# A change to a kernel

A Trainium2 kernel in raw Bass. Each change is traced through the code before it is run; then its result is given, and at the end why.

## The inputs

From the reference program:

~~~python
D_MODEL = 2048
BATCH = 1
SEQ = 512
DEPTH = 1
DEC_BATCH = 8
DEC_SEQ = 4
PAST_LEN = 4096
PAGE_SIZE = 128
HEAD_DIM = 128
N_META = 16
H_ATT = D_MODEL // 256
H_CONV = D_MODEL // 512
H_MLSTM = D_MODEL // 512
D_ATT = H_ATT * HEAD_DIM
D_CONV = H_CONV * HEAD_DIM
D_MLSTM = H_MLSTM * HEAD_DIM
D_MIX = D_ATT + D_CONV + D_MLSTM
CONV_WIDTH = 3
D_FF = 4 * D_MODEL
Q_BLOCK = 128
CHUNK = 128
D_IN = 3 * D_ATT + 3 * D_CONV + 4 * D_MLSTM + 2 * H_MLSTM
ALPHA = (2 * DEPTH) ** 0.25
BETA_INIT = (8 * DEPTH) ** -0.25
SB_SCALE = HEAD_DIM ** -0.5
SB_BIAS_INIT = -6.0
MLSTM_K_SCALE = HEAD_DIM ** -0.5
LN_EPS = 1e-5
RMS_EPS = 1e-6
kernel_name = 'hymba_sb_conv_mlstm_step'
_drawn_inputs = setup_inputs
def setup_inputs(seed: int = 0) -> dict:
    key = jax.random.key(seed)
    ks = jax.random.split(key, 23)
    f32 = jnp.float32
    n_pages = PAST_LEN // PAGE_SIZE
    n_phys = (DEC_BATCH * n_pages * 5) // 4
    def nrm(k, shape, scale=1.0):
        return jax.random.normal(k, shape, f32) * scale
    page_table = jax.random.permutation(ks[4], n_phys)[: DEC_BATCH * n_pages]
    page_table = page_table.reshape(DEC_BATCH, n_pages).astype(jnp.int32)
    return {
        'x_prompt': nrm(ks[0], (BATCH, SEQ, D_MODEL)),
        'x_sample': nrm(ks[1], (DEC_BATCH, DEC_SEQ, D_MODEL)),
        'cache_k': nrm(ks[2], (DEPTH, n_phys, PAGE_SIZE, H_ATT, HEAD_DIM)),
        'cache_v': nrm(ks[3], (DEPTH, n_phys, PAGE_SIZE, H_ATT, HEAD_DIM)),
        'page_table': page_table,
        'state_conv': nrm(ks[5], (DEPTH, DEC_BATCH, CONV_WIDTH - 1, D_CONV)),
        'state_C': nrm(ks[6], (DEPTH, DEC_BATCH, H_MLSTM, HEAD_DIM, HEAD_DIM), 0.1),
        'state_n': nrm(ks[7], (DEPTH, DEC_BATCH, H_MLSTM, HEAD_DIM), 0.1),
        'state_m': nrm(ks[8], (DEPTH, DEC_BATCH, H_MLSTM)),
        'meta_tokens': nrm(ks[9], (N_META, D_MODEL)),
        'w_in': nrm(ks[10], (DEPTH, D_MODEL, D_IN), D_MODEL ** -0.5),
        'sb_bias': SB_BIAS_INIT + nrm(ks[22], (DEPTH, H_ATT), 0.1),
        'conv_w': nrm(ks[11], (DEPTH, CONV_WIDTH, D_CONV), CONV_WIDTH ** -0.5),
        'b_i': nrm(ks[12], (DEPTH, H_MLSTM), 0.1),
        'b_f': 3.0 + nrm(ks[13], (DEPTH, H_MLSTM), 0.5),
        'g_mix': 1.0 + nrm(ks[14], (DEPTH, D_MIX), 0.05),
        'w_out': nrm(ks[15], (DEPTH, D_MIX, D_MODEL), BETA_INIT * D_MIX ** -0.5),
        'ln1_g': 1.0 + nrm(ks[16], (DEPTH, D_MODEL), 0.05),
        'ln1_b': nrm(ks[17], (DEPTH, D_MODEL), 0.02),
        'w_up': nrm(ks[18], (DEPTH, D_MODEL, D_FF), D_MODEL ** -0.5),
        'w_down': nrm(ks[19], (DEPTH, D_FF, D_MODEL), BETA_INIT * D_FF ** -0.5),
        'ln2_g': 1.0 + nrm(ks[20], (DEPTH, D_MODEL), 0.05),
        'ln2_b': nrm(ks[21], (DEPTH, D_MODEL), 0.02),
    }
def setup_inputs(seed=0):
    import zlib
    import numpy as np
    out = dict(_drawn_inputs(seed))
    spreads = {}
    factors = {'ln1_b': 2.687, 'ln2_b': 2.772}
    for name, (base, spread) in spreads.items():
        noise = np.random.default_rng([zlib.crc32(name.encode()), seed]).standard_normal(out[name].shape)
        drawn = base * np.exp(spread * noise) if base else spread * noise
        out[name] = __import__('jax').numpy.asarray(drawn.astype(out[name].dtype))
    for name, factor in factors.items():
        out[name] = (out[name] * factor).astype(out[name].dtype)
    return out
~~~

## The kernel

This version passes the check below. Parts that the changes do not touch are left out, as marked.

~~~python
import math
from contextlib import ExitStack
import concourse.bass as bass
from concourse import mybir
F32 = mybir.dt.float32
F32R = mybir.dt.float32r
I32 = mybir.dt.int32
ALU = mybir.AluOpType
ACT = mybir.ActivationFunctionType
P = 128
D = 2048
KT = D // P
KH = KT // 2
NMETA, SEQ = 16, 512
# ... lines 15 to 21 left out
TM = T - NMETA
HALF_M = TM // 2
# ... lines 24 to 38 left out
class Chain:
    def __init__(self, eng, sem, base=0):
        self.eng, self.sem, self.base, self.n = eng, sem, base, 0
    def __call__(self, ins):
        self.n += 1
        ins.then_inc(self.sem, 1)
        self.eng.wait_ge(self.sem, self.base + self.n)
    def restart(self, base):
        self.base, self.n = base, 0
# ... lines 48 to 103 left out
def phase_project(nc, dram, keep):
    ident, qs, o_dec = (keep[x] for x in ("ident", "qs", "o_dec"))
    base = keep["base"]
    keep["prj_sems"] = []
    RAW, WH, STAGE = 3, 3, 3
    XT = 4 * NTT
    with ExitStack() as ctx:
        def sb(name, shape, dt=F32):
            return ctx.enter_context(nc.sbuf_tensor("prj_" + name, shape, dt))
        def sem(name):
            keep["prj_sems"].append(nc.alloc_semaphore("prj_" + name))
            return keep["prj_sems"][-1]
# ... lines 116 to 147 left out
        S = ps("S", [P, 2, 512])
        O, X = ps("O", [P, 512]), ps("X", [P, 512])
        BANKS = [G[:, i, :] for i in range(4)] + [S[:, 0, :], S[:, 1, :], O[:, :], X[:, :]]
        x_in = [sem(f"x_in{i}") for i in range(NTT)]
        raw_full = [sem(f"raw_full{i}") for i in range(RAW)]
        stored = [sem(f"stored{i}") for i in range(STAGE)]
        k_in = [sem(f"k_in{i}") for i in range(2)]
        v_in = [sem(f"v_in{i}") for i in range(VR)]
        (x_ps, xh_done, xl_done, scratch_out, hi_done, lo_done, unit0_done, chunk_done, evac_done, consts, small_in, pages_in,
         table_in, kt_done, q_done, qk_done, p_done, dve, a_done, aT_ps, aT_done, av_done, o_copied, oT_ps,
         o_taken, gate_in, gate_dve, gate_act, gate_ps, gate_out, att_in) = (sem(x) for x in (
# ... lines 159 to 161 left out
        v_in += [sem(f"v_last{i}") for i in range(EXTRA)]
# ... lines 163 to 169 left out
        def is_stored(eng, u):
            eng.wait_ge(stored[place(u) % STAGE], 16 * (place(u) // STAGE + 1))
        w_in = dram["w_in"][0].rearrange("(k p) n -> p k n", p=P)
        def load_w(eng, n):
            if n >= RAW:
                eng.wait_ge(lo_done, n - RAW + 1)
# ... lines 176 to 183 left out
            eng.dma_start(out, src).then_inc(raw_full[n % RAW], 16)
# ... lines 185 to 321 left out
        def _(pe):
# ... lines 323 to 349 left out
            def chunk(n):
                pe.wait_ge(lo_done, n + 1)
# ... lines 352 to 434 left out
        def _(ac):
            A = nc.scalar.activation
            def high(n):
                ac.wait_ge(raw_full[n % RAW], 16 * (n // RAW + 1))
                if n >= WH:
                    ac.wait_ge(chunk_done, n - WH + 1)
                A(wh[n % WH][:, :, :], raw[n % RAW][:, :, :], ACT.Copy).then_inc(hi_done, 1)
# ... lines 442 to 451 left out
            def evac(u):
# ... lines 453 to 456 left out
                at = half_columns(u, 0).start
# ... lines 458 to 544 left out
        def _(dv):
# ... lines 546 to 550 left out
            def low(n):
                dv.wait_ge(hi_done, n + 1)
                V.tensor_tensor(wl[n % WH][:, :, :], raw[n % RAW][:, :, :], wh[n % WH][:, :, :].bitcast(F32),
                                ALU.subtract).then_inc(lo_done, 1)
# ... lines 555 to 645 left out
def phase_mix(nc, dram, keep, rest):
# ... lines 647 to 649 left out
    with ExitStack() as ctx:
        def sb(name, shape, dt=F32):
            return ctx.enter_context(nc.sbuf_tensor("mix_" + name, shape, dt))
        def sem(name):
            return ctx.enter_context(nc.semaphore("mix_" + name))
# ... lines 655 to 715 left out
        att_in = [sem(f"att_in{i}") for i in range(2)]
        cnv_in = [sem(f"cnv_in{i}") for i in range(2)]
        c0_in = [sem(f"c0_in{i}") for i in range(2)]
        kv_out = [sem(f"kv_out{i}") for i in range(2)]
        mls_in = [sem(f"mls_in{i}") for i in range(2)]
        (small_in, state_in, consts, w_in, state_ps, state_taken, cols_taken, rows_in, kvT_done, kv_act, s_done, p_done, a_done,
# ... lines 722 to 724 left out
         norm_done, w_hi0) = (sem(x) for x in (
# ... lines 726 to 740 left out
        def _(sp):
# ... lines 742 to 770 left out
            rows = dram["gate_scratch"]
            for m in range(HM):
                sp.dma_start(m_row[:, m, :], every_partition(rows[m, 0:T], T)).then_inc(rows_in, 16)
                sp.dma_start(sbc[:, m, :], every_partition(rows[m, T:T + NS], NS)).then_inc(rows_in, 16)
# ... lines 775 to 1352 left out
def phase_out(nc, dram, keep, big):
# ... lines 1354 to 1356 left out
    with ExitStack() as ctx:
# ... lines 1358 to 1370 left out
        def sem(name):
            return ctx.enter_context(nc.semaphore("out_" + name))
# ... lines 1373 to 1384 left out
        raw_full = [sem(f"raw_full{i}") for i in range(2)]
        xr_in = [sem(f"xr_in{i}") for i in range(2)]
        (hi_done, lo_done, unit_done, y_done, consts, small_in,
         hh_done, hl_done, total_done, shift_done, c_done, c2_done, c2_ps, sd1_done,
         x1_done, acc_done, stat_done, sub_done, mul_done, bc_ps, norm_done, dve) = (sem(x) for x in (
# ... lines 1390 to 1395 left out
        def _(sp):
            w_out = dram["w_out"][0].rearrange("(k p) n -> p k n", p=P)
            w_up = dram["w_up"][0].rearrange("(k p) n -> p k n", p=P)
            def load_w(n):
                src, u = (w_out, n % KT) if n < NPASS else (w_up, n - NPASS)
                for i, ks in enumerate(HALF_K):
                    sp.wait_ge(lo_done, 2 * (n - 2) + i + 1)
                    sp.dma_start(raw[n % 2][:, ks, :], src[:, ks, u * P:(u + 1) * P]).then_inc(raw_full[n % 2], 16)
            def load_x(j):
                c, u = divmod(j, KT)
                if j >= 2:
                    sp.wait_ge(y_done, j - 1)
                at = NMETA + c * HALF_M
                sp.dma_start(xr[j % 2][:, :, :], dram["x_scratch"][:, :, u:u + 1, at:at + HALF_M].rearrange("c p a t -> p (c a) t"))\
                    .then_inc(xr_in[j % 2], 16)
            for i in range(2):
                sp.sem_inc(raw_full[i], 32)
# ... lines 1413 to 1421 left out
            for i in range(2):
                sp.wait_ge(raw_full[i], 32 * (KT + 2))
        @block.gpsimd
        def _(po):
            G_ = nc.gpsimd
            G_.memset(eps[:, 1:2], LN_EPS).then_inc(consts, 1)
            for c, cols in enumerate(HALVES):
                for n in range(KT - 1):
                    po.wait_ge(y_done, KT * c + n + 1)
# ... lines 1431 to 1439 left out
        def _(pe):
# ... lines 1441 to 1445 left out
            def unit(j):
                c = j // KT
                pe.wait_ge(lo_done, 2 * (j + 1))
                if j >= 2:
                    pe.wait_ge(y_done, j - 1)
# ... lines 1451 to 1466 left out
            def mean(c):
# ... lines 1468 to 1470 left out
                pe.wait_ge(y_done, KT * (c + 1))
# ... lines 1472 to 1477 left out
            pe.wait_ge(lo_done, 2)
# ... lines 1479 to 1495 left out
            for m in range(2):
                pe.wait_ge(lo_done, 2 * (NPASS + m + 1))
# ... lines 1498 to 1512 left out
        def _(ac):
            A = nc.scalar.activation
            def split_part(n, i):
                if i == 0:
                    ac.wait_ge(raw_full[n % 2], 32 * (n // 2 + 1))
# ... lines 1518 to 1523 left out
            def high(h, c):
                A(cell(xh, h, c), hT[:, h, HALVES[c]], ACT.Copy).then_inc(hh_done, 1)
# ... lines 1526 to 1579 left out
            ac.wait_ge(raw_full[0], 32 * (KT + 2))
# ... lines 1581 to 1583 left out
        def _(dv):
            V = nc.vector
            step = Chain(dv, dve)
            def split_part(n, i):
                dv.wait_ge(hi_done, 2 * n + i + 1)
                V.tensor_tensor(pieces_l[n % 2][i], raw[n % 2][:, HALF_K[i], :], pieces_h[n % 2][i].bitcast(F32), ALU.subtract)\
                    .then_inc(lo_done, 1)
# ... lines 1591 to 1596 left out
            def residual(j):
# ... lines 1598 to 1602 left out
                V.scalar_tensor_tensor(out, xr[j % 2][:, 1, :], ALPHA, out, ALU.mult, ALU.add).then_inc(y_done, 1)
            def from_centre(n, c):
# ... lines 1605 to 1607 left out
                dv.wait_ge(y_done, KT * c + n + 1)
# ... lines 1609 to 1638 left out
            dv.sem_inc(lo_done, 2)
# ... lines 1640 to 1696 left out
            V.tensor_tensor(ring_l[0], raw[0][:, HALF_K[0], :], ring_h[0].bitcast(F32), ALU.subtract).then_inc(lo_done, 1)
CH = 6
NBLK = DFF // (2 * P)
NUP = NBLK - 2
NCHK = NUP // CH
NPAIR = KT // 2
def phase_ff(nc, dram, keep, big):
    xh, xl, raw, ring_h, ring_l, y, G = (big[x] for x in ("xh", "xl", "raw", "ring_h", "ring_l", "y", "G"))
    ident, base, region = keep["ident"], keep["base"], big["at"]
# ... lines 1706 to 1709 left out
    BY_FREE = (0, 2, 1, 3)
# ... lines 1711 to 1714 left out
    W = HALF_M
    Q = [raw[i // 2][:, KH * (i % 2):KH * (i % 2) + KH, :] for i in range(4)]
    all_raw = keep["raw"][:, :, :, :].rearrange("p a k n -> p (a k n)")
    with ExitStack() as ctx:
        def sem(name):
            return ctx.enter_context(nc.semaphore("ff_" + name))
# ... lines 1721 to 1727 left out
        NT, WIDE = 4, 512
        def over(name, shape, at, dt=F32):
# ... lines 1730 to 1738 left out
        SUMS = ("T1", "T3", "T2", "T4")
        COMBOS = 7
        PLACE = (6, 3, 4, 2, 0, 1, 5)
        made = [base[:, KT * T - 4 * W:KT * T + 4 * W], over("made1", [P, 8 * W], U_AT)[:, :]]
        split = [[base[:, (2 * i + j) * COMBOS * W:(2 * i + j + 1) * COMBOS * W] for j in range(2)] for i in range(2)]
        SLOT = 4 * CH * W
        NSLOTS = 20
        window = over("window", [P, NSLOTS, CH, W], region, F32R)
        AHEAD = NSLOTS - 2 * COMBOS
        last_at = 2 * COMBOS * (NCHK - 1)
        spare_at, fourth_at, after_at = (region + at % NSLOTS * SLOT for at in (last_at - AHEAD, last_at, last_at + 4))
        gain, offset = (over(f"vec{i}", [P, D], spare_at + 4 * i * D)[:, :] for i in range(2))
        gain_s, offset_s, rows, out_s = (over(f"sample{i}", [P, WIDE], spare_at + 8 * D + 4 * i * WIDE)[:, :] for i in range(4))
        ident_a, select, part_sum, mv, mv_s, eps = (
            over(x, [P, n], spare_at + 8 * D + 16 * WIDE + 4 * at)[:, :]
            for x, n, at in (("ident_a", P, 0), ("select", P, P), ("part_sum", 96, 2 * P), ("mv", 8, 3 * P), ("mv_s", 8, 3 * P + 8), ("eps", 1, 3 * P + 16)))
        stats, stats_s = (over(x, [P, 4, 6], spare_at + 8 * D + 16 * WIDE + 4 * at) for x, at in (("stats", 3 * P + 32), ("stats_s", 3 * P + 64)))
        uh_end, ul_end = (over(f"u{x}_end", [P, FB, TM], spare_at + 26624 + 4 * i * FB * TM, F32R)[:, :, :] for i, x in enumerate("hl"))
        out = [over(f"out{t}", [P, D], after_at + 4 * t * D)[:, :] for t in range(NT)]
        fourth_h, fourth_l = (over(f"fourth_{i}", [P, KH, P], fourth_at + 4 * i * KH * P, F32R)[:, :, :] for i in range(2))
        X = [[G[2 * i + d // 2][:, d % 2, :] for d in range(DOWN)] for i in range(2)]
        SAMPLE = MEAN = X[1][3]
        QUARTERS = [slice(WIDE * d, WIDE * (d + 1)) for d in range(DOWN)]
        DVE_AT = {x: n + 1 for n, x in enumerate(
            ("moments s", "square s", "moments 0", "centre 0", "scale s", "gain s", "out s", "out 0", "moments 1", "centre 1",
             "out 1", "moments 2", "centre 2", "out 2", "moments 3", "centre 3.0", "centre 3.1", "centre 3.2", "centre 3.3",
             "out 3.0", "out 3.1", "out 3.2", "out 3.3"))}
        ACT_AT = {x: n + 1 for n, x in enumerate(
            ("ident_a", "select", "rows", "sd s", "sd 0", "norm s", "sd 1", "sd 2", "sd 3"))}
        PE_AT = {"rows": 1, "mean": 2, "var": 3}
        POOL_AT = {"eps": 1, "half 0": 2, "half 1": 3, "part_sum": 4}
# ... lines 1770 to 1775 stand in the diff
         sums_made, combo_hi, combo_lo, y_out, small_in, sample_ps, end_act, end_dve, end_pool, dve, stored, third_made, first_made,
         made_here) = (
            sem(x) for x in ("hi_done lo_done up_done sum_done copied added relu_done positive uh_done low_done down_ps y_done turned "
                             "sums_made combo_hi combo_lo y_out small_in sample_ps end_act end_dve end_pool dve stored third_made first_made made_here".split()))
        block = ctx.enter_context(nc.Block())
        HALVES = [slice(0, HALF_M), slice(HALF_M, TM)]
        NLOW, NSPILL = 17, 4
        FIRST_ADDS = KT
        def part(slot, kp):
            h, c = divmod(slot, 2)
            return y[:, KH * h + 2 * kp:KH * h + 2 * kp + 2, HALVES[c]]
        def pair(x, i, kp):
            return x[i][:, 2 * kp:2 * kp + 2, :]
        def first_tile(t):
            return (t + KH) % KT
        def last_raw(d):
            return flat(Q[LAST_FREE[d]]).rearrange("p (k n) -> p k n", k=FB)
        def tokens(t):
            return slice(P * t, P * (t + 1))
        def base_of(g):
            return FIRST + UP * g
        def product_at(g, n):
            return DOWN + UP * g + n + 1
        def sums_of(g):
            return 4 * g
        def five_at(g, role):
            v = g - NUP
            return (6, v) if role == 3 else (2 * role + v % 2, v // 2)
        def in_halves(g, role):
            return role in (1, 2) and (g - NUP) % 2 == 1
        def weights_of(g, role):
            return Q[role] if g < NUP else ROLE[role][(g - NUP) % 2]
        def weights_in(g, role):
            if g < NUP:
                return raw_full[role], 16 * (g + 2)
            place, times = five_at(g, role)
            return five_full[place], (32 if in_halves(g, role) else 16) * (times + 1)
        def ring(x, n, wide):
            return x[n % RING] if wide else x[n % RING][:, 0:CH, :].rearrange("p (a b) n -> p a (b n)", a=3)
# ... lines 1815 to 1818 left out
        def block_u(b, k, c):
            at = 4 + 2 * (1 - k) + c
            return made[half_of(b)][:, at * W:(at + 1) * W]
# ... lines 1822 to 1825 left out
        def sum_of(b, name):
            at = SUMS.index(name)
            return made[half_of(b)][:, at * W:(at + 1) * W]
        def combos(b):
            return made[half_of(b)][:, 0:COMBOS * W]
        def banks_of(g):
            return [G[2 * ((g + 1) % 2) + i // 2][:, i % 2, 0:W] for i in range(4)]
# ... lines 1833 to 1838 stand in the diff
            w_down = dram["w_down"][0].rearrange("(b p) n -> p b n", p=P)
            w_pairs = dram["w_down"][0].rearrange("(b h p) n -> p h b n", h=2, p=P)
            def load_up(q, b):
                sp.dma_start(Q[q], w_up[:, KH * (q % 2):KH * (q % 2) + KH, (FB * b + q // 2) * P:(FB * b + q // 2 + 1) * P])\
                    .then_inc(raw_full[q], 16)
            def load_down(q, b, t):
                sp.dma_start(flat(Q[q]).rearrange("p (k n) -> p k n", k=FB), w_down[:, FB * b:FB * (b + 1), t * P:(t + 4) * P])\
                    .then_inc(raw_full[q], 16)
            def load_role(g, role):
                if g < NUP:
                    load_up(role, block_of(g))
                    return
                chunk, p = divmod(g - NUP, NPAIR)
                k0, cols = 1 + CH * chunk, slice((2 * p + role // 2) * P, (2 * p + role // 2 + 1) * P)
                landed, to = five_full[five_at(g, role)[0]], weights_of(g, role)
                if in_halves(g, role):
                    for i in range(2):
                        sp.dma_start(to[:, :, P * i:P * (i + 1)], w_pairs[:, role % 2, k0 + i:k0 + CH:2, cols]).then_inc(landed, 16)
                else:
                    sp.dma_start(to.rearrange("p a (b n) -> p (a b) n", n=P), w_pairs[:, role % 2, k0:k0 + CH, cols]).then_inc(landed, 16)
            def spill(b):
                i = half_of(b)
                chunk, k = divmod(b - 1, CH)
                sp.wait_ge(combo_lo, b)
# ... lines 1863 to 1872 stand in the diff
                sp.dma_start(y[:, 2 * p:2 * p + 2, :], dram["y_scratch"][:, 2 * p:2 * p + 2, :]).then_inc(y_in[p % 2], 16)
# ... lines 1874 to 1930 stand in the diff
            load_role(g + 2, 1)
            for v in range(NVISIT - 1):
                g = NUP + v
                chunk, p = divmod(v, NPAIR)
                more, border = chunk < NCHK - 1, p == NPAIR - 1
                if v > 0:
                    for role, n in ((0, 4), (2, 5), (1, 6)):
                        sp.wait_ge(lo_done, base_of(g - 1) + n + 1)
                        load_role(g + 1, role)
                early = AHEAD // 2
# ... lines 1941 to 1961 stand in the diff
                if v < NPAIR - 2:
                    if v == 1:
                        sp.wait_ge(spilled[1], 16 * NUP)
                    refill_y(v + 2)
                if v == NVISIT - NPAIR + 1:
                    sp.wait_ge(up_done, product_at(NGRP - NPAIR - 1, 6))
# ... lines 1968 to 1973 left out
            for d, ready in enumerate((base_of(NGRP - 2) + 7, base_of(NGRP - 1) + 5, base_of(NGRP - 1) + 5, base_of(NGRP - 1) + 6)):
                sp.wait_ge(lo_done, ready)
# ... lines 1976 to 1988 left out
            for q in range(4):
                sp.wait_ge(raw_full[q], 16 * NBLK)
            sp.wait_ge(stored, 16 * (DOWN + NT - 1 + DOWN))
        @block.tensor
        def _(pe):
# ... lines 1994 to 1998 left out
            def up_plain():
                for n, q in enumerate(BY_FREE):
                    pe.wait_ge(lo_done, n + 1)
# ... lines 2002 to 2006 left out
                    last.then_inc(up_done, 1)
            def down_first():
                for d in range(DOWN):
                    n = DOWN + d
                    pe.wait_ge(lo_done, n + 1)
# ... lines 2012 to 2014 left out
                    for i in range(4):
                        t = 4 * d + i
                        if t >= 2:
                            pe.wait_ge(y_done, t - 1)
                        else:
                            pe.wait_ge(copied, t + 1)
                        for c, cols in enumerate(HALVES):
# ... lines 2022 to 2025 left out
            def seven(g):
                banks, wide = banks_of(g), g < NUP
                v = g - NUP
                for n, (role, x) in enumerate(PRODUCTS):
                    pe.wait_ge(lo_done, base_of(g) + n + 1)
                    if n == 0:
                        if g == 0:
                            pe.wait_ge(copied, 4)
                        elif g == 1:
                            pe.wait_ge(y_done, FIRST_ADDS)
                        elif g < NUP + 2:
                            pe.wait_ge(added, 3 * (g - 1))
                            pe.wait_ge(copied, 4 + 4 * (g - 1))
                        else:
                            pe.wait_ge(y_done, y_adds(v - 1))
                    elif wide and n in (3, 5, 6):
                        pe.wait_ge(copied, 4 + 4 * g + {3: 1, 5: 3, 6: 4}[n])
                    elif n in (3, 5, 6):
                        pe.wait_ge(y_done, y_adds(v) + {3: 1, 5: 4, 6: 5}[n])
                    if wide:
                        hi, lo, nk = HI[x], LO[x], KH
# ... lines 2047 to 2053 stand in the diff
                    w_hi, w_lo = (x[(base_of(g) + n) % RING] for x in (ring_h, ring_l))
                    for k in range(nk):
                        last = third(banks[BANK_OF[n]], w_hi[:, k, :], w_lo[:, k, :], hi[:, k, :], lo[:, k, :],
                                     n in OPENS and k == 0, k == nk - 1, onto=n not in OPENS)
                    last.then_inc(up_done, 1)
            def samples():
                pe.wait_ge(relu_done, NBLK)
                for d in range(DOWN):
                    pe.wait_ge(raw_full[LAST_FREE[d]], 16 * NBLK)
                pe.wait_ge(y_done, y_adds(NVISIT))
# ... lines 2064 to 2073 left out
            def down_last(base):
# ... lines 2075 to 2077 left out
                for t in range(NT):
                    if t >= 2:
                        pe.wait_ge(end_dve, DVE_AT[f"centre {t - 2}"])
                    for d in range(DOWN):
                        if t == 0:
                            pe.wait_ge(lo_done, base + d + 1)
# ... lines 2084 to 2094 left out
                        if t == 0 and d == 2:
                            pe.wait_ge(end_act, ACT_AT["rows"])
# ... lines 2097 to 2108 left out
        def _(ac):
            A = nc.scalar.activation
            def high(n, src, wide=True):
                if n >= FIRST + RING:
                    ac.wait_ge(up_done, n - FIRST - RING + DOWN + 1)
                elif n >= DOWN + RING:
                    ac.wait_ge(down_ps, 4 * (n - DOWN - RING + 1))
                elif n >= RING:
                    ac.wait_ge(up_done, n - RING + 1)
                A(ring(ring_h, n, wide), src, ACT.Copy).then_inc(hi_done, 1)
            def take(m, out):
                A(two(out), G[m][:, :, 0:HALF_M], ACT.Copy).then_inc(copied, 1)
            def turn_high(x, kp, made, times):
                ac.wait_ge(made, times)
                A(pair(HI, x, kp), pair(WHOLE, x, kp), ACT.Copy).then_inc(turned, 1)
# ... lines 2124 to 2126 left out
            for n in range(1, 3):
                high(n, Q[BY_FREE[n]])
            ac.wait_ge(relu_done, 1)
            A(uh[:, :, :], u2, ACT.Copy).then_inc(uh_done, 1)
            for kp in range(4):
                turn_high(T3, kp, third_made, kp + 1)
                turn_high(T2, kp, made_here, 2 * kp + 1)
                turn_high(T4, kp, made_here, 2 * kp + 2)
                n = 3 + kp
                if n >= 4:
                    ac.wait_ge(raw_full[BY_FREE[n % 4]], 16)
                high(n, Q[BY_FREE[n % 4]])
            ac.wait_ge(up_done, DOWN)
# ... lines 2140 to 2149 stand in the diff
                else:
                    ac.wait_ge(sum_done, sums_of(g) + {3: 2, 4: 3, 5: 1, 6: 4}[n])
                high(base_of(g) + n, weights_of(g, PRODUCTS[n][0]), g < NUP)
            def copy(out, bank, g, n):
                ac.wait_ge(up_done, product_at(g, n))
                A(out, bank, ACT.Copy).then_inc(copied, 1)
            def next_high(g, n):
                if g + 1 < NGRP:
                    high_of(g + 1, n)
                else:
                    ac.wait_ge(raw_full[LAST_FREE[n]], 16 * NBLK)
                    ac.wait_ge(lo_done, base_of(NGRP - 1) + 7)
                    high(base_of(NGRP) + n, Q[LAST_FREE[n]])
# ... lines 2163 to 2167 left out
            def combos_high(b):
                i = half_of(b)
                ac.wait_ge(sums_made, 4 * b)
                if b <= 2:
                    ac.wait_ge(y_out, 16 * NSPILL)
                else:
                    ac.wait_ge(spilled[i], 32 * ((b - 1) // 2))
# ... lines 2175 to 2195 left out
            for v in range(NVISIT):
# ... lines 2197 to 2201 left out
                if v == NVISIT - NPAIR + 1:
                    ac.wait_ge(up_done, product_at(NGRP - NPAIR - 1, 6))
# ... lines 2204 to 2208 left out
            ac.wait_ge(raw_full[LAST_FREE[3]], 16 * NBLK)
            A(fourth_h, Q[LAST_FREE[3]], ACT.Copy).then_inc(hi_done, 1)
# ... lines 2211 to 2215 left out
            ac.wait_ge(sample_ps, PE_AT["rows"])
            A(rows, SAMPLE, ACT.Copy).then_inc(end_act, 1)
# ... lines 2218 to 2225 left out
            A(out_s, rows, ACT.Identity, scale=mv_s[:, 4:5], bias=mv_s[:, 5:6]).then_inc(end_act, 1)
            for t in range(1, NT):
                deviation(t)
        @block.vector
        def _(dv):
            V = nc.vector
            def low(n, src, wide=True):
                dv.wait_ge(hi_done, n + 1)
                V.tensor_tensor(ring(ring_l, n, wide), src, ring(ring_h, n, wide).bitcast(F32), ALU.subtract).then_inc(lo_done, 1)
            def relu_square(x):
# ... lines 2236 to 2241 stand in the diff
                V.tensor_tensor(out, in0, in1, op).then_inc(sum_done, 1)
            def accumulate(out, in1):
                V.tensor_tensor(out, out, in1, ALU.add).then_inc(added, 1)
            def make(x, in0, in1, op, kp):
                V.tensor_tensor(pair(WHOLE, x, kp), in0, in1, op).then_inc(made_here, 1)
            def turn_low(x, kp, n):
                dv.wait_ge(turned, n)
                V.tensor_tensor(pair(LO, x, kp), pair(WHOLE, x, kp), pair(HI, x, kp).bitcast(F32), ALU.subtract).then_inc(low_done, 1)
            def first_low(kp):
                turn_low(T1, kp, 13 + kp)
            def low_of(g, n):
                low(base_of(g) + n, weights_of(g, PRODUCTS[n][0]), g < NUP)
            def next_low(g, n):
                if g + 1 < NGRP:
                    low_of(g + 1, n)
                else:
                    low(base_of(NGRP) + n, Q[LAST_FREE[n]])
# ... lines 2259 to 2262 left out
            def third_sum(g):
                dv.wait_ge(sum_done, sums_of(g) + 1)
                dv.wait_ge(lo_done, base_of(g) + 2)
# ... lines 2266 to 2271 left out
            dv.sem_inc(lo_done, 1)
            dv.wait_ge(copied, 2)
            relu_square(u2)
            low(1, Q[BY_FREE[1]])
            dv.wait_ge(uh_done, 1)
            V.tensor_tensor(ul[:, :, :], u2, uh[:, :, :].bitcast(F32), ALU.subtract).then_inc(low_done, 1)
            low(2, Q[BY_FREE[2]])
            for kp in range(4):
                third, second = (pair(WHOLE, x, kp) for x in (T3, T2))
                dv.wait_ge(third_made, kp + 1)
                make(T2, third, part(0, kp), ALU.add, kp)
                dv.wait_ge(made_here, 2 * kp + 1)
                make(T4, part(2, kp), second, ALU.subtract, kp)
                turn_low(T3, kp, 3 * kp + 1)
                dv.wait_ge(made_here, 2 * kp + 2)
# ... lines 2287 to 2305 stand in the diff
            def last_add(g):
                dv.wait_ge(up_done, product_at(g, 6))
                dv.wait_ge(copied, 4 + 4 * g + 3)
                accumulate(block_u(block_of(g), 0, 1), banks_of(g)[2])
            second_sum(0)
            for g in range(NUP):
# ... lines 2312 to 2320 left out
                dv.wait_ge(up_done, product_at(g, 2))
# ... lines 2322 to 2328 left out
                dv.wait_ge(up_done, product_at(g, 5))
# ... lines 2330 to 2334 left out
            def to_y(out, src):
                V.scalar_tensor_tensor(out, src, 1.0 / ALPHA, out, ALU.mult, ALU.add).then_inc(y_done, 1)
            def last_to_y(g):
                v = g - NUP
                dv.wait_ge(up_done, product_at(g, 6))
                dv.wait_ge(y_done, y_adds(v) + 4)
                to_y(y[:, 2 * (v % NPAIR), HALVES[1]], banks_of(g)[2])
            for v in range(NVISIT):
# ... lines 2343 to 2351 left out
                dv.wait_ge(up_done, product_at(g, 0))
# ... lines 2353 to 2356 left out
                dv.wait_ge(up_done, product_at(g, 1))
                to_y(y[:, right, HALVES[0]], banks[3])
                low_of(g, 4)
                dv.wait_ge(up_done, product_at(g, 2))
                dv.wait_ge(y_done, y_adds(v) + 1)
                to_y(y[:, left, HALVES[0]], banks[1])
                low_of(g, 5)
                dv.wait_ge(up_done, product_at(g, 3))
                to_y(y[:, left, HALVES[1]], banks[0])
                low_of(g, 6)
                dv.wait_ge(up_done, product_at(g, 4))
# ... lines 2368 to 2373 left out
                dv.wait_ge(up_done, product_at(g, 5))
                dv.wait_ge(y_done, y_adds(v) + 5)
# ... lines 2376 to 2381 left out
            V.tensor_tensor(fourth_l, Q[LAST_FREE[3]], fourth_h.bitcast(F32), ALU.subtract).then_inc(lo_done, 1)
# ... lines 2383 to 2409 left out
            dv.wait_ge(end_act, ACT_AT["rows"])
# ... lines 2411 to 2438 left out
            for d, cols in enumerate(QUARTERS):
# ... lines 2440 to 2442 left out
            for d, cols in enumerate(QUARTERS):
# ... lines 2444 to 2446 left out
        def _(po):
# ... lines 2448 to 2450 left out
            for kp in range(4):
                G_.tensor_tensor(pair(WHOLE, T3, kp), part(3, kp), part(1, kp), ALU.subtract).then_inc(third_made, 1)
            po.wait_ge(up_done, DOWN)
            for kp in range(4):
                G_.tensor_tensor(pair(WHOLE, T1, kp), part(1, kp), part(0, kp), ALU.subtract).then_inc(first_made, 1)
            for b in range(1, NUP + 1):
                po.wait_ge(relu_done, b + 1)
                if b == 1:
                    po.wait_ge(y_out, 16 * NSPILL)
                elif b > 2:
                    po.wait_ge(combo_lo, b - 2)
                made_sum(sum_of(b, "T3"), block_u(b, 1, 1), block_u(b, 0, 1), ALU.subtract)
                made_sum(sum_of(b, "T1"), block_u(b, 0, 1), block_u(b, 0, 0), ALU.subtract)
                po.wait_ge(sums_made, 4 * b - 3)
# ... lines 2465 to 2470 stand in the diff
                G_.tensor_tensor(part_sum[:, NS * i:NS * (i + 1)], ident[:, 2 * NS * i:2 * NS * i + NS], ident[:, 2 * NS * i + NS:2 * NS * (i + 1)],
                                 ALU.add).then_inc(end_pool, 1)
            po.wait_ge(end_pool, POOL_AT["half 1"])
            G_.tensor_tensor(part_sum[:, 2 * NS:3 * NS], part_sum[:, 0:NS], part_sum[:, NS:2 * NS], ALU.add).then_inc(end_pool, 1)
def phase_mlp(nc, dram, keep):
    with ExitStack() as ctx:
# ... lines 2477 to 2479 left out
        for n, name in (("ring_h", "wh"), ("ring_l", "wl")):
            two_slots, third = keep[name + "0"], ctx.enter_context(nc.sbuf_tensor(f"big_{name}2", [P, KH, P], F32R))
            big[n] = [two_slots[:, 0:KH, :], two_slots[:, KH:KT, :], third[:, :, :]]
        big["at"] = -(-nc.sbuf_base // 32) * 32
        for n, j in (("h", 0), ("l", 1)):
            tiles = [nc.alloc_sbuf_tensor_at(f"big_x{n}{i}", [P, KH, HALF_M], F32R, offset=big["at"] + (at + j) * COMBO)[:, :, :]
                     for i, at in enumerate(COMBO_AT)]
# ... lines 2487 to 2502 left out
        base = sb("base", [P, KT * T + 2 * TM])
# ... lines 2504 to 2527 left out
def kernel(**inputs):
# ... lines 2529 to 2532 left out
    arrays, dram = {}, {}
# ... lines 2534 to 2536 left out
        dram[name] = nc.dram_tensor("in_" + name, a.shape, mybir.dt.from_np(a.dtype), kind="ExternalInput").ap()
    for name, shape in _OUTS:
        dram[name] = nc.dram_tensor("out_" + name, shape, F32, kind="ExternalOutput").ap()
    dram["x_scratch"] = nc.dram_tensor("x_scratch", (2, P, KT, T), F32, kind="Internal").ap()
    dram["prj_scratch"] = nc.dram_tensor("prj_scratch", (NUNIT, P, T), F32, kind="Internal").ap()
    dram["gate_scratch"] = nc.dram_tensor("gate_scratch", (HM, T + NS), F32, kind="Internal").ap()
    dram["y_scratch"] = nc.dram_tensor("y_scratch", (P, KT, TM), F32, kind="Internal").ap()
    dram["u_scratch"] = nc.dram_tensor("u_scratch", (NCHK, 2, 7, P, CH, HALF_M), F32, kind="Internal").ap()
# ... lines 2545 to 2547 left out
~~~

## The check

Each version is built for the chip and then run in the instruction-level simulator with its race detector on. The run must end, and the outputs must be finite and agree with the reference within bounds. A version can fail by a data race, a semaphore race, a deadlock, NaN or inf, wrong values, a read of memory that it has not written, or a refusal by the build. The simulator fills memory that was never written with NaN and refuses most reads of bytes that still belong to an earlier tile.

## Change 1, to the kernel above

~~~diff
--- before.py
+++ after.py
@@ -1770,6 +1770,7 @@
         raw_full = [sem(f"raw_full{i}") for i in range(4)]
         five_full = [sem(f"five_full{i}") for i in range(7)]
         spilled = [sem(f"spilled{i}") for i in range(2)]
+        win_first = [sem(f"win_first{i}") for i in range(COMBOS)]
         win_in = [sem(f"win_in{i}") for i in range(COMBOS)]
         y_in = [sem(f"y_in{i}") for i in range(2)]
         (hi_done, lo_done, up_done, sum_done, copied, added, relu_done, positive, uh_done, low_done, down_ps, y_done, turned,
@@ -1833,6 +1834,10 @@
         def y_adds(v):
             return FIRST_ADDS + 7 * v
         u2_end = made[half_of(LAST_BLK)][:, 4 * W:8 * W].rearrange("p (a n) -> p a n", a=FB)
+        def fill_window(eng, chunk, n, j):
+            at = 2 * COMBOS * chunk + 2 * n + j
+            eng.dma_start(window[:, at % NSLOTS, :, :].bitcast(F32), dram["u_scratch"][chunk, j, PLACE[n]])\
+                .then_inc(win_in[n] if chunk else win_first[n], 16)
         @block.sync
         def _(sp):
             w_up = dram["w_up"][0].rearrange("(k p) n -> p k n", p=P)
@@ -1863,10 +1868,6 @@
                 for j in range(2):
                     sp.dma_start(dram["u_scratch"][chunk, j, :, :, k, :].rearrange("c p t -> p c t"),
                                  split[i][j].rearrange("p (c t) -> p c t", c=COMBOS)).then_inc(spilled[i], 16)
-            def fill_window(chunk, n, j):
-                at = 2 * COMBOS * chunk + 2 * n + j
-                sp.dma_start(window[:, at % NSLOTS, :, :].bitcast(F32), dram["u_scratch"][chunk, j, PLACE[n]])\
-                    .then_inc(win_in[n], 16)
             def refill_y(p):
                 if p >= 2:
                     sp.wait_ge(y_done, y_adds(p - 2) + 1)
@@ -1874,57 +1875,36 @@
             for d in range(DOWN):
                 sp.wait_ge(lo_done, d + 1)
                 load_down(BY_FREE[d], 0, first_tile(4 * d))
+            def spill_y(i):
+                rows = slice(KT // NSPILL * i, KT // NSPILL * (i + 1))
+                sp.dma_start(dram["y_scratch"][:, rows, :], y[:, rows, :]).then_inc(y_out, 16)
             for d in range(DOWN):
                 sp.wait_ge(lo_done, DOWN + d + 1)
                 load_role(0, BY_FREE[d])
-            def spill_y(i):
-                rows = slice(KT // NSPILL * i, KT // NSPILL * (i + 1))
-                sp.dma_start(dram["y_scratch"][:, rows, :], y[:, rows, :]).then_inc(y_out, 16)
-            sp.wait_ge(y_done, FIRST_ADDS)
-            spill_y(3)
+            for i in range(NSPILL):
+                sp.wait_ge(y_done, KT // NSPILL * (i + 1))
+                spill_y(first_tile(KT // NSPILL * i) // (KT // NSPILL))
             for g in range(NUP - 1):
                 sp.wait_ge(lo_done, base_of(g) + 5)
                 load_role(g + 1, 0)
-                if g == 0:
-                    spill_y(0)
                 sp.wait_ge(sum_done, sums_of(g) + 4)
                 load_role(g + 1, 3)
-                if g == 0:
-                    spill_y(1)
                 sp.wait_ge(lo_done, base_of(g) + 6)
                 load_role(g + 1, 2)
-                if g == 0:
-                    spill_y(2)
                 sp.wait_ge(lo_done, base_of(g) + 7)
                 load_role(g + 1, 1)
                 spill(g + 1)
             g = NUP - 1
-            def fill_first(product, places):
-                sp.wait_ge(up_done, product_at(g, product))
-                for at in places:
-                    fill_window(0, at // 2, at % 2)
-            for i in range(2):
-                sp.wait_ge(spilled[i], 32 * (CH // 2))
-            fill_first(0, (0, 1))
             sp.wait_ge(sum_done, sums_of(g) + 4)
             load_role(g + 1, 3)
-            fill_first(1, (2, 3))
-            sp.wait_ge(lo_done, base_of(g) + 5)
-            load_role(g + 1, 0)
-            fill_first(1, (4,))
-            fill_first(2, (5,))
-            sp.wait_ge(lo_done, base_of(g) + 6)
-            load_role(g + 1, 2)
-            fill_first(2, (6, 7))
+            for role, n in ((0, 4), (2, 5)):
+                sp.wait_ge(lo_done, base_of(g) + n + 1)
+                load_role(g + 1, role)
             sp.wait_ge(y_out, 16 * NSPILL)
             sp.wait_ge(spilled[0], 16 * NUP)
             refill_y(0)
             sp.wait_ge(lo_done, base_of(g) + 7)
             load_role(g + 1, 1)
-            fill_first(3, (8, 9))
-            fill_first(4, (10, 11))
-            fill_first(4, (12,))
-            fill_first(5, (13,))
             sp.wait_ge(up_done, product_at(g, 6))
             load_role(g + 2, 0)
             load_role(g + 2, 2)
@@ -1941,21 +1921,21 @@
                 if more and border:
                     sp.wait_ge(up_done, product_at(g, 0))
                     for j in range(2):
-                        fill_window(chunk + 1, early, j)
+                        fill_window(sp, chunk + 1, early, j)
                 sp.wait_ge(sum_done, sums_of(g) + 4)
                 load_role(g + 1, 3)
                 if more and border:
                     for n in range(early + 1, COMBOS):
                         sp.wait_ge(up_done, product_at(g, n - early))
                         for j in range(2):
-                            fill_window(chunk + 1, n, j)
+                            fill_window(sp, chunk + 1, n, j)
                 elif more and 3 <= p < 3 + early:
                     if p == 3:
                         for i in range(2):
                             sp.wait_ge(spilled[i], 32 * (CH // 2) * (chunk + 2))
                         sp.wait_ge(up_done, product_at(g - 4, 6))
                     for j in range(2):
-                        fill_window(chunk + 1, p - 3, j)
+                        fill_window(sp, chunk + 1, p - 3, j)
                 if v == 0:
                     refill_y(1)
                     spill(NUP)
@@ -2047,7 +2027,7 @@
                     else:
                         chunk, p = divmod(v, NPAIR)
                         if p == 0:
-                            pe.wait_ge(win_in[n], 32 * (chunk + 1))
+                            pe.wait_ge(*((win_in[n], 32 * chunk) if chunk else (win_first[n], 32)))
                         at = 2 * COMBOS * chunk + 2 * n
                         hi, lo = (window[:, (at + j) % NSLOTS, :, :] for j in range(2))
                         nk = CH
@@ -2140,10 +2120,10 @@
             ac.wait_ge(low_done, 1)
             for m in range(2):
                 take(2 + m, u2[:, 1 - m, :])
+            ac.wait_ge(raw_full[BY_FREE[3]], 16)
+            high(7, Q[BY_FREE[3]])
             for kp in range(4):
                 turn_high(T1, kp, first_made, kp + 1)
-            ac.wait_ge(raw_full[BY_FREE[3]], 16)
-            high(7, Q[BY_FREE[3]])
             def high_of(g, n):
                 if n in (0, 1, 2):
                     ac.wait_ge(*weights_in(g, PRODUCTS[n][0]))
@@ -2236,6 +2216,8 @@
                 V.scalar_tensor_tensor(x, x, 0.0, x, ALU.max, ALU.mult).then_inc(relu_done, 1)
             def add_first(t):
                 dv.wait_ge(down_ps, t + 1)
+                if t >= KH and t % 2 == 0:
+                    dv.wait_ge(first_made, (t - KH) // 2 + 1)
                 out = two(y[:, first_tile(t), :])
                 V.scalar_tensor_tensor(out, G[t % 2][:, :, 0:HALF_M], 1.0 / ALPHA, out, ALU.mult, ALU.add).then_inc(y_done, 1)
             def combine(out, in0, in1, op):
@@ -2287,19 +2269,19 @@
                 turn_low(T2, kp, 3 * kp + 2)
                 turn_low(T4, kp, 3 * kp + 3)
                 low(3 + kp, Q[BY_FREE[(3 + kp) % 4]])
-            for t in range(3):
+            for t in range(5):
                 add_first(t)
-            for kp in range(4):
-                first_low(kp)
-                add_first(3 + kp)
             low(7, Q[BY_FREE[3]])
-            add_first(7)
+            for t in (5, 6):
+                add_first(t)
             dv.wait_ge(copied, 4)
             relu_square(u2)
-            add_first(8)
+            for t in (7, 8):
+                add_first(t)
             low_of(0, 0)
-            for t in (9, 10, 11, 12):
-                add_first(t)
+            for kp in range(4):
+                add_first(9 + kp)
+                first_low(kp)
             low_of(0, 1)
             for t in (13, 14, 15):
                 add_first(t)
@@ -2465,6 +2447,12 @@
                 made_sum(sum_of(b, "T2"), sum_of(b, "T3"), block_u(b, 0, 0), ALU.add)
                 po.wait_ge(sums_made, 4 * b - 1)
                 made_sum(sum_of(b, "T4"), block_u(b, 1, 0), sum_of(b, "T2"), ALU.subtract)
+            for i in range(2):
+                po.wait_ge(spilled[i], 32 * (CH // 2))
+            for product, places in enumerate(((0, 1), (2, 3, 4), (5, 6, 7), (8, 9), (10, 11, 12), (13,))):
+                po.wait_ge(up_done, product_at(NUP - 1, product))
+                for at in places:
+                    fill_window(po, 0, at // 2, at % 2)
             po.wait_ge(up_done, product_at(NGRP - NPAIR - 1, 6))
             G_.memset(eps, LN_EPS).then_inc(end_pool, 1)
             for i in range(2):
~~~

### Trace

**Step 1. The hunks in order.**
- Seven new semaphores `win_first`.
- `fill_window` moves out of the SP function, takes an engine, and signals `win_first[n]` for chunk 0 and `win_in[n]` otherwise.
- SP: `spill_y` runs right after the role loads, in four steps on `y_done`. The `fill_first` calls and the `spilled` wait in front of them leave SP. Later fills pass `sp`.
- PE: the wait before product n becomes `win_first[n]`, 32 in chunk 0 and `win_in[n]`, 32·chunk after.
- ACT: `high(7)` moves ahead of the four `turn_high(T1)`.
- DVE: `add_first` gains a `first_made` wait; `first_low`, `low(7)`, `relu_square(u2)` and the adds are reordered.
- Pool: after the block sums it waits on `spilled` and `up_done` and issues the 14 chunk 0 fills.

**Step 2. The early spills of y.** `first_tile(t)` is (t+8)%16. After four adds, tiles 8..11 are final. The first trip waits for `y_done` 4 and spills 8//4 = 2, rows 8..11. Next come 8 adds with rows 12..15, 12 with 0..3, and 16 with 4..7. Each DMA reads just the rows that its wait covers. Could a printed user of `y_out` take a partial count? Pool b=1, ACT `b <= 2` and SP `refill_y(0)` all wait for 64, and 64 needs the last spill, which is issued after `y_done` 16.

**Step 3. Adds against the T1 reader.** Pool computes T1[kp] from `part(1, kp)` and `part(0, kp)`, which are tiles 2kp and 2kp+1. `add_first(8)` writes tile 0, 9 tile 1, 10 tile 2. Formerly all the `first_low` calls preceded add 8 and carried the order. Now the wait is at even t ≥ 8: t=8 needs `first_made` 1, t=10 needs 2, t=14 needs 4. The odd t follows its pair's wait. For tiles 8..15, T3's reads are covered by `third_made`, and T4's, DVE's own earlier reads, by its wait on `made_here` 2kp+2. The write-after-read is closed by `dv.wait_ge(first_made, (t - KH) // 2 + 1)`.

**Step 4. Does the new order deadlock?** The ring has three slots and DOWN is 4.
- ACT `high(7)` waits for `down_ps` 4·(7−4−3+1) = 4. PE t=2 needs `y_done` 1 and t=3 needs 2; these come from adds 0 and 1, which precede DVE's `low(7)`.
- Add 4 needs `down_ps` 5, so PE d=1, which needs `lo_done` 6 from `low(5)`. That is in the earlier kp loop.
- `low(7)` needs `hi_done` 8, available after `down_ps` 4. Its ring slot 1 was last used by n=4, and the same wait covers that use.
- Adds 7 and 8 need `down_ps` 8 and 9. Tile t=8 needs `lo_done` 7, which exists. Add 8's `first_made` 1 needs Pool, whose only printed gate is `up_done` 4, from the plain products.
- `low_of(0, 0)` is n=8, and ACT needs `down_ps` 8 there. ACT's T1 splits before it need only `first_made`.
- Adds 9..12: t=12 needs `lo_done` 8, from `low(7)`. `first_low(kp)` needs `turned` 13+kp. ACT's order among `turned` increments is unchanged, so the count is right.
- `low_of(0, 1)` needs `down_ps` 12; add 12 already saw 13. The group 0 weights are loaded by SP before its first `y_done` wait, and the last load needs only `lo_done` 8.
No cycle appears.

**Step 5. Is T1's low part ready for the group 0 products?** `low_of(0, 0)` now precedes `first_low`, and `seven` shows no `low_done` wait. Could a product read LO[T1] early, or a copy after product 0 overwrite WHOLE[T1]? PE's `down_first` comes before `seven(0)` by the numbering of the ring. Its t=15 waits for `y_done` 14, which is `add_first(13)`. DVE issues that after `first_low(3)`, and the Trainium skill's TensorE page calls ScalarE and VectorE queues strict FIFO. Thus every product of group 0 follows T1's split. The lines defining WHOLE and PRODUCTS are left out, yet this order does not depend on them.

**Step 6. The chunk 0 fills: source.** DFF is 8192, so NBLK = 32, NUP = 30, NCHK = 5. Chunk 0 holds blocks 1..6, three per half, two DMAs each: 3·32 = 96 = `32 * (CH // 2)`. Might increments of blocks 7 and 8 meet that 96 while an older spill is still in flight? Spill(7) waits for `combo_lo` 7, and ACT's `combos_high(7)` first waits for `spilled[i]` at 32·3. One half's spills are therefore serial, and 96 means those three blocks have landed. Pool takes both halves itself, so the waits removed from SP came along.

**Step 7. The fills: destination.** A slot is 4·6·272 = 6528 bytes; a product's pair of x tiles is 2·8704 = 17408, if COMBO_AT lays the pairs in product order (its line is left out).
- Product 0 frees 17408: slots 0 and 1 end at 13056.
- Product 1 frees 34816: slot 4 ends at 32640.
- Product 2 frees 52224: slot 7 ends exactly at 52224.
- Product 3 frees 69632: slot 9 ends at 65280.
- Product 4 frees 87040: slot 12 ends at 84864.
- Product 5 frees 104448: slot 13 ends at 91392.
The old calls used the same products per place: 4 after 1, 5 after 2, 12 after 4, 13 after 5. The removed neighbours on `lo_done` concern raw weights and still guard the role loads.

**Step 8. PE's waits and the mixed queues.** Product n takes places 2n and 2n+1, two DMAs of 16, so `win_first[n]` reaches 32 only with both landed. Chunk 1 waits for `win_in[n]` 32·1, chunk 4 for 128, matching four fills. No semaphore mixes Pool and SP completions. SP refills slot 0 for chunk 1 after `up_done` of a product in the border group v=7, itself after PE's `win_first` waits, so the two writers are ordered.

**Step 9. Legality and Pool's neighbours.** Both sides are F32 after `bitcast`, so there is no cast, and a plain copy from GpSimd is allowed. Rows are 6528 contiguous bytes per partition, few descriptors. `fill_window` is defined before the block functions, as are `window`, `PLACE` and `u_scratch`. Seven more semaphores join 56 or so in this phase; the kernel-wide total cannot be formed from the printed lines. Pool's next task, `memset(eps)`, belongs to a later group, so waiting for group 29 holds up nothing that group 29 needs; block 30's sums are issued first.

**Step 10. Weighing.** No fault was found. The riskiest new access is the DVE add over tiles 0..7 while Pool still reads them for T1, closed by the `first_made` wait; next is T1's late split, closed by t=15's wait on `y_done` 14. What remains is unseen: the semaphore total and any left-out drain of `win_in`. The forecast is a pass.

Verdict before the run: it passes the check (chance of passing: 84 in 100).

### Result

The version passed the check.

## Why change 1 passed

A near version failed with a data race:

~~~text
RaceCondition: Single-core race (core 0)
WRITE(base) without proper synchronization with prior op READ(base) which is Pool instruction #239, but this WRITE is only synchronized with Pool instructions through #238.
Prior Instruction I-37974 :  PL TensorTensor wait:S[ff_up_done]>=4 out=[dt.float32@ff_whole1_20738_set:[[2176, 128], [1, 544]]] in=[dt.float32@base_set+288:[[10048, 128], [560, 2], [1, 272]], dt.float32@base_set+16:[[10048, 128], [560, 2], [1, 272]]] op=AluOpType.subtract  update:S[ff_first_made]++1
[cut]
~~~

From that version to this one:

~~~diff
--- before.py
+++ after.py
@@ -1771,4 +1771,5 @@
         five_full = [sem(f"five_full{i}") for i in range(7)]
         spilled = [sem(f"spilled{i}") for i in range(2)]
+        win_first = [sem(f"win_first{i}") for i in range(COMBOS)]
         win_in = [sem(f"win_in{i}") for i in range(COMBOS)]
         y_in = [sem(f"y_in{i}") for i in range(2)]
@@ -1837,5 +1838,5 @@
             at = 2 * COMBOS * chunk + 2 * n + j
             eng.dma_start(window[:, at % NSLOTS, :, :].bitcast(F32), dram["u_scratch"][chunk, j, PLACE[n]])\
-                .then_inc(win_in[n], 16)
+                .then_inc(win_in[n] if chunk else win_first[n], 16)
         @block.sync
         def _(sp):
@@ -2027,5 +2028,5 @@
                         chunk, p = divmod(v, NPAIR)
                         if p == 0:
-                            pe.wait_ge(win_in[n], 32 * (chunk + 1))
+                            pe.wait_ge(*((win_in[n], 32 * chunk) if chunk else (win_first[n], 32)))
                         at = 2 * COMBOS * chunk + 2 * n
                         hi, lo = (window[:, (at + j) % NSLOTS, :, :] for j in range(2))
@@ -2216,4 +2217,6 @@
             def add_first(t):
                 dv.wait_ge(down_ps, t + 1)
+                if t >= KH and t % 2 == 0:
+                    dv.wait_ge(first_made, (t - KH) // 2 + 1)
                 out = two(y[:, first_tile(t), :])
                 V.scalar_tensor_tensor(out, G[t % 2][:, :, 0:HALF_M], 1.0 / ALPHA, out, ALU.mult, ALU.add).then_inc(y_done, 1)
~~~

The easiest place to break is the reordered `add_first` on the Vector engine. Pool forms T1 from `part(1, kp)` and `part(0, kp)`, which are tiles 2kp and 2kp+1 of `base`. Adds 8 to 15 overwrite tiles 0 to 7 in place. Before the change, all four `first_low(kp)` calls stood before `add_first(8)`. Each waits for `turned`, and ACT's `turn_high(T1, kp, first_made, kp + 1)` waits for Pool, so the order was carried by that chain. The change moves each `first_low(kp)` behind `add_first(9 + kp)`. Now `dv.wait_ge(first_made, (t - KH) // 2 + 1)` carries it: t=8 waits for 1, t=14 for 4, and each odd t follows its pair.

The near version lacks that wait. Its message names a Pool subtract that reads `base_set+288` and `base_set+16`, writes `ff_whole1` and increments `ff_first_made`: T1 with kp=0. The write is synchronized only through Pool instruction #238, likely the last T3 subtract, which `third_made` covers. The writer is not named; it is likely `add_first(8)`, on tile 0. The deciding rule, from the message and code: a write must be ordered after another engine's read of those bytes. The message says nothing about the separate `win_first` edit, and no run shows it alone.

On a chip. No chip run of this version is shown, and a pass in the simulator leaves that open.

The trace in hindsight. Step 3 decided it: it named the order lost with `first_low`, and closed it by the new `first_made` wait that the near version lacks. One number is false, in step 9: "join 56 or so". The printed lists give 22 indexed semaphores and 27 named ones, so 49 before the change and 56 with the seven added; the conclusion there does not depend on it. The other counts hold, among them 96 for `spilled`, 6528 bytes per slot and `down_ps` 4, 8 and 12. Step 7 rested partly on the left-out `COMBO_AT` line and step 9 on an unseen semaphore total. The pass settles for the checker both the total and the feared left-out drain of `win_in`.

To carry over. When an engine's calls are reordered, list what other engines' reads the moved calls had waited for indirectly, and check that each in-place write that now comes earlier still follows a wait that covers those reads.
